# A change to a kernel

A Trainium2 kernel in raw Bass. Each change is traced through the code before it is run; then its result is given, and at the end why.

## The inputs

From the reference program:

~~~python
D_MODEL = 1024
BATCH = 1
SEQ = 512
DEPTH = 1
CTX_LEN = 256
GRID_W = 64
EXPAND = 2
D_INNER = EXPAND * D_MODEL
D_FOURIER = D_INNER // 4
FOURIER_GROUP = 64
N_FOURIER_GROUPS = D_FOURIER // FOURIER_GROUP
D_SSD = D_INNER - D_FOURIER
SSD_HEAD_DIM = 64
N_SSD_HEADS = D_SSD // SSD_HEAD_DIM
N_BC_GROUPS = 4
HEADS_PER_GROUP = N_SSD_HEADS // N_BC_GROUPS
D_STATE = 128
CONV_K = 3
CONV_CH = D_SSD + 2 * N_BC_GROUPS * D_STATE
CHUNK = 128
D_PROJ = 2 * D_FOURIER + D_SSD + CONV_CH + 2 * N_SSD_HEADS
PROJ_SPLITS = (D_FOURIER, 2 * D_FOURIER, 2 * D_FOURIER + D_SSD, 2 * D_FOURIER + D_SSD + CONV_CH)
EPS = 1e-6
DEPTH_2 = 2
HEAD_DIM = 64
HG_HEADS = 4
HG_WIDTH = HG_HEADS * HEAD_DIM
HG_CHUNK = 64
ATT_HEADS = 8
ATT_KV_HEADS = 2
ATT_WIDTH = ATT_HEADS * HEAD_DIM
ATT_KV_WIDTH = ATT_KV_HEADS * HEAD_DIM
WINDOW = 128
ROPE_THETA = 10000.0
SG_GROUPS = 4
SG_WIDTH = SG_GROUPS * HEAD_DIM
SG_CHUNK = 128
MIX_WIDTH = HG_WIDTH + ATT_WIDTH + SG_WIDTH
D_FF = 2816
N_NORMS = 8
def setup_inputs(seed=0):
    out = dict(first_inputs(seed))
    for name, value in second_inputs(seed + 1).items():
        if name != "x":
            out[name + "_2"] = value
    return out
def setup_inputs(seed=0):
    import zlib
    import numpy as np
    out = dict(_drawn_inputs(seed))
    spreads = {}
    factors = {'ctx': 8.0,
     'c_ctx': 8.0,
     'conv_b': 4.689,
     'd_skip': 4.04,
     'ssd_norm_w': 2.971,
     'b_fourier': 24.215,
     'attn_sinks_2': 8.0,
     'sg_ln_gain_2': 3.16,
     'hgrn_norm_gain_2': 3.584}
    for name, (base, spread) in spreads.items():
        noise = np.random.default_rng([zlib.crc32(name.encode()), seed]).standard_normal(out[name].shape)
        drawn = base * np.exp(spread * noise) if base else spread * noise
        out[name] = __import__('jax').numpy.asarray(drawn.astype(out[name].dtype))
    for name, factor in factors.items():
        out[name] = (out[name] * factor).astype(out[name].dtype)
    return out
~~~

## The kernel

This version passes the check below. Parts that the changes do not touch are left out, as marked.

~~~python
from contextlib import ExitStack
import numpy as np
import concourse.bass as bass
from concourse import mybir
F32 = mybir.dt.float32
F32R = mybir.dt.float32r
I32 = mybir.dt.int32
U8 = mybir.dt.uint8
ALU = mybir.AluOpType
ACT = mybir.ActivationFunctionType
AX = mybir.AxisListType
P = 128
SEQ = 512
# ... lines 14 to 67 left out
    bank, earlier, last, ring = [], [], {}, 0
# ... lines 69 to 92 left out
    def done(self, name, *keys, bank_of=None):
        s = self.sem(name)
        self.n[name] += 1
        for key in keys:
            assert (name, key) not in self.values, (name, key)
            self.values[name, key] = self.n[name]
        if bank_of is not None:
            self.freed[bank_of] = (name, self.n[name])
        return s, 1
    def after(self, name, key):
        if self.counted is None:
            return self.sem(name), 1
        return self.sem(name), self.counted[0][name, key]
# ... lines 106 to 110 left out
LEVELS = [1, 2, 4, 8, 16, 32, 64]
# ... lines 112 to 116 left out
def fixed_tables():
# ... lines 118 to 129 left out
    levels = np.zeros((P, len(LEVELS) + 1, P), np.float32)
    levels[:, 0] = p == f
    for n, b in enumerate(LEVELS):
        levels[:, n + 1] = (p // (2 * b) == f // (2 * b)) & (p % (2 * b) < b) & (f % (2 * b) >= b)
# ... lines 134 to 144 left out
    return table, levels.reshape(P, -1), dft_c, np.ascontiguousarray(dft_t.reshape(P, -1))
# ... lines 146 to 151 left out
def build(nc, a, out, counted, stages):
# ... lines 153 to 155 left out
    with ctx:
        ev = Events(nc, ctx, counted)
        done, after, bank_free = ev.done, ev.after, ev.bank_free
        base = -(-nc.sbuf_base // 32) * 32
        def at(name, offset, shape, dt=F32):
            return nc.alloc_sbuf_tensor_at(name, [P, *shape], dt, offset=base + offset)
        def loads(*names):
            return {n: ctx.enter_context(nc.semaphore(f"loaded_{n}")) for n in names}
        KB = 1024
# ... lines 165 to 172 left out
        DYN = CONST + 15 * KB
        table = at("table", CONST, [C_COLS])
        masks = at("masks", CONST + 5 * KB, [len(LEVELS) + 1, P], U8)
# ... lines 176 to 178 left out
        masks_f = at("masks_f", DYN + 28 * KB, [len(LEVELS) + 1, P])
        par2 = at("par2", CONST + 6 * KB, [DEPTH, P2_COLS])
        lower = at("lower", CONST + 6 * KB + 640, [DEPTH, 2, 2])
        small = at("small", CONST + 6 * KB + 704, [80])
        cos_t = at("cos_t", CONST + 7 * KB, [SEQ])
        sin_t = at("sin_t", CONST + 9 * KB, [SEQ])
        inv_rms = at("inv_rms", CONST + 11 * KB, [SEQ])
        sq_sum = at("sq_sum", CONST + 13 * KB, [SEQ])
        tmp = [at(f"tmp{i}", DYN + 88 * KB + 2 * KB * i, [SEQ]) for i in range(3)]
        SM = DYN + 94 * KB
        act_hi = at("act_hi", DYN, [FT, SEQ], F32R)
        act_lo = at("act_lo", DYN + 44 * KB, [FT, SEQ], F32R)
        y_dyn = at("y_dyn", DYN, [KT, SEQ])
        z = at("z", DYN, [IN_T, SEQ])
        mixpar = at("mixpar", DYN + 36 * KB, [M2_COLS])
        MX = DYN + 39 * KB
        gate_b = at("gate_b", MX, [2, SEQ])
        key_k = at("key_k", MX + 4 * KB, [2, SEQ])
        diff = at("diff", MX + 8 * KB, [2, SEQ])
        q_dec = at("q_dec", MX + 12 * KB, [2, SEQ])
        k_dec = at("k_dec", MX + 16 * KB, [2, SEQ])
        hg_att = at("hg_att", MX + 20 * KB, [4, SEQ])
        k_tok = at("k_tok", MX + 28 * KB, [2, 4, P])
        v_tok = at("v_tok", MX + 32 * KB, [2, 4, P])
        state = at("state", MX + 36 * KB, [3, 2, P])
# ... lines 204 to 209 stand in the diff
        mask_r = at("mask_r", MX + 22 * KB, [2 * P], F32R)
        ident_r = at("ident_r", MX + 23 * KB, [P], F32R)
        stat = [at(f"stat{i}", MX + 14 * KB + 64 * i, [7, 2]) for i in range(3)]
        ln_sq = at("ln_sq", MX + 44 * KB, [2, SEQ])
        sg_tok = ln_sq[:, :, :].rearrange("p g (n f) -> p (g n) f", f=2 * P)
        sg_w = at("sg_w", SM, [4, P])
        ctx_raw = at("ctx_raw", DYN + 56 * KB, [KT, CTX])
        ctx_hi = at("ctx_hi", DYN + 40 * KB, [KT, CTX], F32R)
        ctx_lo = at("ctx_lo", DYN + 48 * KB, [KT, CTX], F32R)
        x_sq = at("x_sq", DYN, [KT, SEQ])
        ctx_sq = at("ctx_sq", DYN + 16 * KB, [KT, CTX])
        x_scaled = at("x_scaled", DYN, [KT, SEQ])
        ctx_scaled = at("ctx_scaled", DYN + 64 * KB, [KT, CTX])
        x_tok = at("x_tok", DYN, [4, D_SSD])
        b_x = at("b_x", DYN + 24 * KB, [4, SEQ])
        c_x = at("c_x", DYN + 32 * KB, [4, SEQ])
        dt = [None, at("dt1", 91 * KB, [SEQ + CTX]), at("dt2", DYN + 91 * KB, [SEQ + CTX]), at("dt3", DYN + 88 * KB, [SEQ + CTX])]
        dt_raw = at("dt_raw", 88 * KB, [SEQ + CTX])
        ctx_tok = at("ctx_tok", DYN + 64 * KB, [2, D_SSD])
        ctx_b_tok = at("ctx_b_tok", DYN + 76 * KB, [2, 4 * P])
        conv = [at(f"conv{i}", DYN + (80 + 3 * i) * KB, [SEQ + CTX]) for i in range(2)]
        ctx_weighted = [at(f"ctx_weighted{i}", DYN + (80 + 3 * i) * KB, [2, GC]) for i in range(2)]
        cum = at("cum", CONST + 7 * KB, [SEQ + CTX])
# ... lines 233 to 281 left out
        bank = [banks[:, i] for i in range(8)]
# ... lines 283 to 397 left out
        def _(act):
# ... lines 399 to 449 left out
            def log_and_exp():
                act.preload_act_table_set("natural_log_exp_and_others")
            def inverse_root(*sums):
                for key, n, src, dst in sums:
                    act.wait_ge(*after("summed", key))
                    act.activation(dst, src, ACT.Ln, scale=1.0 / n, bias=eps).then_inc(*done("log", key))
                for key, n, src, dst in sums:
                    act.wait_ge(*after("log", key))
                    act.activation(dst, dst, ACT.Exp, scale=-0.5).then_inc(*done("inverse", key))
            def y_out(stage, q, k, y):
                log_and_exp()
# ... lines 461 to 471 left out
            def hgrn_gates(layer):
                act.wait_ge(*after("z", (layer, 3)))
                act.activation(gate_b[:, :, :], z[:, 2:4], ACT.Sigmoid)
                act.activation(key_k[:, :, :], z[:, 2:4], ACT.Sigmoid, scale=-1.0).then_inc(*done("hg_act", ("hg_sig", layer)))
            def hgrn_logs(layer):
                log_and_exp()
                act.wait_ge(*after("hg_step", ("hg_ln_in", layer)))
                act.activation(diff[:, :, :], diff[:, :, :], ACT.Ln)
                act.activation(q_dec[:, :, :], q_dec[:, :, :], ACT.Ln).then_inc(*done("hg_act", ("hg_ln", layer)))
            def hgrn_decays(layer, n):
                b = LEVELS[n - 1]
                act.wait_ge(*after("hg_diff", (layer, n)))
                d = diff[:, :, :].rearrange("p g (r s) -> p (g r) s", s=2 * b)
                act.activation(d[:, :, b:2 * b], d[:, :, b:2 * b], ACT.Exp)
                act.activation(d[:, :, 0:b], d[:, :, 0:b], ACT.Exp, scale=-1.0)\
                    .then_inc(*done("hg_exp", (layer, n)))
            def hgrn_chunk_decays(layer):
                act.wait_ge(*after("hg_diff", (layer, "end")))
                act.activation(diff[:, :, :], diff[:, :, :], ACT.Exp)
                act.activation(e_tot[:, :, :], tot[:, :, :], ACT.Exp)
                act.activation(gate_b[:, :, :], gate_b[:, :, :], ACT.Exp).then_inc(*done("hg_exp", (layer, "end")))
            def hgrn_tokens(layer):
                for g in range(2):
                    for name, b, tok in (("hg_kt", 4 + g, k_tok), ("hg_vt", 6 + g, v_tok)):
                        act.wait_ge(*after(name, (layer, g)))
                        act.activation(tok[:, g], bank[b].rearrange("p (n f) -> p n f", f=P), ACT.Copy)\
                            .then_inc(*done(name + "ok", (layer, g)))
            def hgrn_out(layer):
                for g in range(2):
                    act.wait_ge(*after("hg_o", (layer, g)))
# ... lines 502 to 510 stand in the diff
                    mix_high(layer, g, hg_o[:, g])
            def attention(layer):
                act.activation(ident_r[:], ident, ACT.Copy)
                act.activation(mask_r[:], table[:, C_AMASK:C_AMASK + 2 * P], ACT.Copy, scale=1.0 / SCALE)\
                    .then_inc(*done("att_exp", (layer, "mask")))
                act.wait_ge(*after("att_vt", layer))
                act.activation(va_tok[:, :, :], mix_bank[1][:].rearrange("p (n f) -> p n f", f=P), ACT.Copy)\
                    .then_inc(*done("att_vtok", layer))
                def exps(i):
                    w0 = P if i % 4 == 0 else 0
                    st, sc = stat[i % 3], scores[i % 3]
                    act.wait_ge(*after("att_shift", (layer, i)))
                    if i >= 3:
                        act.wait_ge(*after("att_turned", (layer, i - 3)))
                    for e in range(2):
                        act.activation(sc[:, e, w0:], bank[2 * (i % 2) + e][:, w0:2 * P], ACT.Exp, bias=st[:, 1, e:e + 1],
                                       scale=SCALE, accum_out=st[:, 3, e:e + 1])
                    act.activation(st[:, 4], st[:, 2], ACT.Exp).then_inc(*done("att_exp", (layer, i)))
                def turned(i):
                    k0 = 1 if i % 4 == 0 else 0
                    act.wait_ge(*after("att_turned", (layer, i)))
                    act.activation(probs_t[i % 2][:, :, k0:], turn_bank[i % 2][:].rearrange(
                        "p (e k f) -> p e k f", e=2, f=P)[:, :, k0:], ACT.Copy).then_inc(*done("att_pt", (layer, i)))
                def heads_out(t):
                    act.wait_ge(*after("att_o", (layer, t)))
                    mix_high(layer, 4 + t, mix_bank[t % 2][:])
                for i in range(16 + 2):
                    if i < 16:
# ... lines 539 to 549 stand in the diff
                act.activation(ln_sq[:, :, :], z[:, 10:12], ACT.Square).then_inc(*done("sg_act", ("ln_sq", layer)))
            def gating_tokens(layer):
                for g in range(2):
                    act.wait_ge(*after("sg_pe", ("sg_vt", (layer, g))))
                    act.activation(sg_tok[:, :, g * P:(g + 1) * P], acc[2 + g][:].rearrange("p (n f) -> p n f", f=P),
                                   ACT.Copy).then_inc(*done("sg_act", ("sg_tok", (layer, g))))
            def gating_high(layer):
                for g in range(2):
                    act.wait_ge(*after("mix_out", (layer, 2 + g)))
                    mix_high(layer, 2 + g, z[:, 8 + g])
            def first_block_act():
                act.dma_start(par1[:, :], a["par1"]).then_inc(ld["par1"], 16)
                load_tables()
                act.dma_start(h[:, :, :], a["x"].rearrange("p (k t) -> p k t", t=SEQ)).then_inc(ld["h"], 16)
                act.dma_start(ctx_raw[:, :, :], a["ctx"].rearrange("p (k t) -> p k t", t=CTX)).then_inc(ld["ctx"], 16)
                act.dma_start(dft_c[:, :], a["dft_c"]).then_inc(ld["dft_c"], 16)
                act.wait_ge(ld["par1"], 16)
                act.activation(c_silu[:, :, :], par1[:, P1_C:P1_C + 2 * KT].rearrange("p (k c) -> p k c", c=2), ACT.Silu)\
                    .then_inc(*done("c_silu", 0))
                act.wait_ge(*after("c_silu", 0))
                act.activation(c_parts[:, :, 0:2], c_silu[:, :, :], ACT.Copy).then_inc(*done("c_silu", "high"))
                log_and_exp()
                def ada_high(u):
# ... lines 573 to 600 left out
                inverse_root(("x", D, norm_bank[:], inv_rms[:]), ("ctx", D, mix_bank[0][:, 0:CTX], sq_sum[:, 0:CTX]))
# ... lines 602 to 661 left out
                for v in range(-6, HEADS):
# ... lines 663 to 691 left out
                    if v in SUM_SLOTS:
                        gs = SUM_SLOTS.index(v)
                        inverse_root((("ssd", gs), 3 * P, bank[3], tmp[0][:]))
                    if g < GROUPS and j == 5:
                        act.wait_ge(*after("zs", 3 * g + 2))
                        act.activation(zs[:, 3 * g:3 * g + 3], zs[:, 3 * g:3 * g + 3], ACT.Silu).then_inc(*done("zs_silu", g))
                        log_and_exp()
                group_squares(GROUPS - 1)
                high_parts(units_at("out1", 0) + SLOTS)
                for t in range(KT, MIX_T):
                    if t == MIX_T - 3:
                        inverse_root((("ssd", GROUPS - 1), 3 * P, bank[3], tmp[0][:]))
                    mix1_high_part(t)
                act.dma_start(h[:, :, :], a["x"].rearrange("p (k t) -> p k t", t=SEQ)).then_inc(ld["x_again"], 16)
                for m in range(KT):
# ... lines 707 to 709 left out
                    if m == 3:
                        turn_angles()
                        log_and_exp()
# ... lines 713 to 742 left out
            def step_sizes():
                log_and_exp()
# ... lines 745 to 805 left out
            for layer in range(DEPTH):
                for s in range(4):
                    q = (layer, s)
                    if s == 3:
                        act.dma_start(ple_raw[:, :, :], a["ple"][layer].rearrange("p (k t) -> p k t", t=SEQ))\
                            .then_inc(ld[f"ple{layer}"], 16)
                    norm_in(q, par2[:, layer, P2_NORM + 16 * s:P2_NORM + 16 * s + KT])
                    high_parts(units_to(q) + SLOTS + 3)
                    inverse_root((("pre", q), D, norm_bank[:], inv_rms[:]))
                    high_parts(units_to(q) + SLOTS + 4)
                    if s in (0, 2):
                        gu = ("gu", layer, s // 2)
                        for j in range(FT):
                            tile_ready(gu, 2 * j + 1, KT)
                            act.wait_ge(*after("gate_scaled", (q, j)))
                            act.activation(tmp[0][:], tmp[0][:], ACT.Silu).then_inc(*done("silu", (q, j)))
                            act.wait_ge(*after("act_formed", (q, j)))
                            act.activation(act_hi[:, j], tmp[1][:], ACT.Copy).then_inc(*done("act_high", (q, j)))
                            if j == 0:
                                high_parts(units_to(q) + SLOTS + 5)
                        y_out(("down", layer, s // 2), q, FT, y_over_x)
                    elif s == 1:
                        act.dma_start(mixpar[:, :], a["mixpar"][layer]).then_inc(ld[f"mix{layer}"], 16)
                        def projected(m):
                            tile_ready(("in2", layer), m, KT)
                        for m in range(4):
                            projected(m)
# ... lines 833 to 857 stand in the diff
                        for m in range(KT):
                            tile_ready(("gate", layer), m, KT)
                            if m == 3:
                                act.wait_ge(ld[f"ple{layer}"], 16)
                                act.activation(ple_hi[:, :, :], ple_raw[:, :, :], ACT.Copy)\
                                    .then_inc(*done("ple_high", layer))
                            act.wait_ge(*after("gate2_scaled", (layer, m)))
                            act.activation(y_dyn[:, m], tmp[m % 2][:], ACT.Sigmoid)\
                                .then_inc(*done("gate2", (layer, m)))
                        log_and_exp()
                        for m in range(KT):
                            tile_ready(("proj", layer), m, PLE_T)
                            act.wait_ge(*after("y_formed", (q, m)))
                            squares("y_sq", q, m, y_dyn[:, m])
                        inverse_halves(("post", q))
            high_parts(units)
        @block.vector
        def _(v):
            def sq_add(name, q, k):
                if k == KT - 1 and name != "h_sq":
                    return
                v.wait_ge(*after(name, (q, k)))
                if 0 < k < KT - (name != "h_sq"):
# ... lines 881 to 915 left out
            def hgrn_clear(layer):
                v.memset(hg_att[:, :, :], 0.0)
                v.memset(k_dec[:, :, :], 0.0)
                v.memset(state[:, :, :, :], 0.0).then_inc(*done("hg_step", ("hg_cleared", layer)))
            def hgrn_gates(layer):
                v.wait_ge(*after("hg_act", ("hg_sig", layer)))
                for g in range(2):
                    floor, rest = lower[:, layer, g, 0:1], lower[:, layer, g, 1:2]
                    v.tensor_scalar(key_k[:, g], key_k[:, g], rest, None, ALU.mult)
                    v.tensor_scalar(gate_b[:, g], gate_b[:, g], rest, floor, ALU.mult, ALU.add)\
                        .then_inc(*done("hg_step", ("hg_gate", (layer, g))))
                v.wait_ge(*after("hg_step", ("hg_gate", (layer, 1))))
                v.tensor_scalar(diff[:, :, :], gate_b[:, :, :], 2.0 ** -60, None, ALU.max)
                v.tensor_scalar(q_dec[:, :, :], gate_b[:, :, :], 2.0 ** 60, 1.0, ALU.mult, ALU.min)\
                    .then_inc(*done("hg_step", ("hg_ln_in", layer)))
            def hgrn_cumulate(layer):
                v.wait_ge(*after("hg_act", ("hg_ln", layer)))
                v.tensor_tensor(diff[:, :, :], diff[:, :, :], q_dec[:, :, :], ALU.add)\
                    .then_inc(*done("hg_step", ("hg_log", layer)))
                v.wait_ge(*after("hg_step", ("hg_log", layer)))
                for g in range(2):
                    for n in range(4):
                        c = slice(n * P, (n + 1) * P)
                        v.tensor_tensor_scan(gate_b[:, g, c], diff[:, g, c], diff[:, g, c], 0.0,
                                             ALU.add, ALU.bypass).then_inc(*done("hg_cum", (layer, g, n)))
                v.wait_ge(*after("hg_cum", (layer, 1, 3)))
                b4 = gate_b[:, :, :].rearrange("p g (n f) -> p g n f", f=P)
                v.tensor_copy(tot[:, :, :], b4[:, :, :, P - 1]).then_inc(*done("hg_step", ("hg_tot", layer)))
                hgrn_diffs(layer, 1)
            def hgrn_diffs(layer, n):
                b = LEVELS[n - 1]
                src = gate_b[:, :, :].rearrange("p g (r s) -> p (g r) s", s=2 * b)
                dst = diff[:, :, :].rearrange("p g (r s) -> p (g r) s", s=2 * b)
                v.tensor_tensor(dst, src, src[:, :, b - 1:b].broadcast_to([P, SEQ // b, 2 * b]), ALU.subtract)\
                    .then_inc(*done("hg_diff", (layer, n)))
            def hgrn_masked(layer, n):
                v.wait_ge(*after("hg_scores", (layer, n)))
                if n:
                    v.wait_ge(*after("hg_masked", (layer, n - 1, 3)))
                else:
                    v.wait_ge(*after("hg_step", ("hg_cleared", layer)))
                m = masks[:, n].unsqueeze(1).broadcast_to([P, 4, P])
                for e in range(4):
                    v.copy_predicated(hg_att[:, e].rearrange("p (n f) -> p n f", f=P), m,
                                      bank[4 + e].rearrange("p (n f) -> p n f", f=P))\
# ... lines 961 to 970 stand in the diff
                qd, kd = halves(q_dec[:, :, :]), halves(k_dec[:, :, :])
                v.tensor_tensor(qd[:, :, b:], qs[:, :, b:], d[:, :, b:], ALU.mult)
                v.tensor_tensor(kd[:, :, 0:b], ks[:, :, 0:b], d[:, :, 0:b], ALU.mult)\
                    .then_inc(*done("hg_dec", (layer, n)))
                v.wait_ge(*after("hg_dec", (layer, n)))
                if n < len(LEVELS):
                    hgrn_diffs(layer, n + 1)
                else:
                    v.tensor_tensor(diff[:, :, :].rearrange("p g (n f) -> p (g n) f", f=P),
# ... lines 980 to 986 stand in the diff
                v.tensor_tensor(k_dec[:, :, :], key_k[:, :, :], diff[:, :, :], ALU.mult)
                v.tensor_tensor(q_dec[:, :, :], z[:, 0:2], gate_b[:, :, :], ALU.mult)\
                    .then_inc(*done("hg_dec", (layer, "end")))
                hgrn_masked(layer, len(LEVELS))
            def hgrn_states(layer):
                for g in range(2):
                    v.wait_ge(*after("hg_kv", (layer, g)))
                    for n in range(3):
                        for e in range(2):
                            s = slice(64 * e, 64 * e + 64)
                            kv = bank[4 + g][s, n * P + 64 * e:n * P + 64 * e + 64]
                            if n == 0:
                                v.tensor_copy(state[s, 0, g, s], kv).then_inc(*done("hg_state", (layer, g, n, e)))
                            else:
                                v.wait_ge(*after("hg_state", (layer, g, n - 1, e)))
                                v.scalar_tensor_tensor(state[s, n, g, s], state[s, n - 1, g, s],
                                                       e_tot[s, g, n:n + 1], kv, ALU.mult, ALU.add)\
                                    .then_inc(*done("hg_state", (layer, g, n, e)))
            def hgrn_out(layer):
# ... lines 1006 to 1012 stand in the diff
                    v.wait_ge(*after("hg_step", ("hg_normed", (layer, g))))
                    v.scalar_tensor_tensor(hg_o[:, g], hg_o[:, g], par2[:, layer, P2_HG:P2_HG + 1], z[:, 6 + g],
                                           ALU.mult, ALU.mult).then_inc(*done("mix_out", (layer, g)))
            def attention(layer):
                def rotate(i):
                    zi = z[:, 12 if i == 0 else 13 + i]
                    v.wait_ge(*after("att_rot", (layer, i)))
                    if i:
                        v.wait_ge(*after("att_roped", (layer, i - 1)))
                    v.tensor_tensor(tmp[0][:], zi, cos_t[:], ALU.mult)
                    v.tensor_tensor(tmp[1][:], rot_bank[i], sin_t[:], ALU.mult)\
                        .then_inc(*done("att_roped", ("att_rot_terms", (layer, i))))
                    v.wait_ge(*after("att_roped", ("att_rot_terms", (layer, i))))
                    v.tensor_tensor(zi, tmp[0][:], tmp[1][:], ALU.add).then_inc(*done("att_roped", (layer, i)))
                def shifts(i):
                    t, w0 = i // 4, P if i % 4 == 0 else 0
                    st = stat[i % 3]
                    sink = par2[:, layer, P2_SINK + 2 * t:P2_SINK + 2 * t + 2]
                    v.wait_ge(*after("att_scores", (layer, i)))
                    if i >= 3:
                        v.wait_ge(*after("att_turned", (layer, i - 3)))
                    v.tensor_reduce(st[:, 0], banks[:, 2 * (i % 2):2 * (i % 2) + 2, w0:2 * P], AX.X, ALU.max)\
                        .then_inc(*done("att_shift", ("att_max", (layer, i))))
                    v.wait_ge(*after("att_shift", ("att_max", (layer, i))))
                    v.scalar_tensor_tensor(st[:, 1], st[:, 0], -SCALE, sink, ALU.mult, ALU.min)\
                        .then_inc(*done("att_shift", ("att_max2", (layer, i))))
                    v.wait_ge(*after("att_shift", ("att_max2", (layer, i))))
                    v.tensor_tensor(st[:, 2], st[:, 1], sink, ALU.subtract).then_inc(*done("att_shift", (layer, i)))
                def probabilities(i):
                    st = stat[i % 3]
                    v.wait_ge(*after("att_exp", (layer, i)))
                    v.tensor_tensor(st[:, 5], st[:, 3], st[:, 4], ALU.add).then_inc(*done("att_probs", ("att_den", (layer, i))))
                    v.wait_ge(*after("att_probs", ("att_den", (layer, i))))
                    v.reciprocal(st[:, 6], st[:, 5]).then_inc(*done("att_probs", (layer, i)))
                rotate(0)
                rotate(1)
                for i in range(16 + 3):
                    if i < 16:
                        shifts(i)
                    if i < 3:
# ... lines 1053 to 1058 stand in the diff
                        mix_low(layer, 4 + (i - 6) // 4, mix_bank[(i - 6) // 4 % 2][:])
            def gating_center(layer):
                v.wait_ge(*after("sg_pe", ("ln_mean", layer)))
                v.scalar_tensor_tensor(z[:, 10:12], acc[2][:].unsqueeze(1).broadcast_to([P, 2, SEQ]), -1.0 / (2 * P),
                                       z[:, 10:12], ALU.mult, ALU.add).then_inc(*done("sg_step", ("ln_x", layer)))
            def gating_scale(layer):
                v.wait_ge(ld[f"mix{layer}"], 16)
                tri = table[:, C_TRI:C_TRI + P].unsqueeze(1).broadcast_to([P, 4, P])
                v.tensor_tensor(sg_w[:, :, :], mixpar[:, M2_SGW:M2_COLS].rearrange("p (g t) -> p g t", t=P), tri,
                                ALU.mult).then_inc(*done("sg_step", ("sg_w", layer)))
                v.wait_ge(*after("inverse", (layer, "ln")))
                for g in range(2):
                    v.scalar_tensor_tensor(z[:, 10 + g], z[:, 10 + g], par2[:, layer, P2_LN + g:P2_LN + g + 1], tmp[2][:],
                                           ALU.mult, ALU.mult).then_inc(*done("sg_step", ("ln_out", (layer, g))))
            def gating_out(layer):
                for g in range(2):
                    v.wait_ge(*after("sg_pe", ("sg_mixed", (layer, g))))
                    bias = mixpar[:, M2_SGB + g * P:M2_SGB + (g + 1) * P].unsqueeze(1).broadcast_to([P, 4, P])
                    v.tensor_tensor(z[:, 10 + g].rearrange("p (n f) -> p n f", f=P),
                                    acc[2 + g][:].rearrange("p (n f) -> p n f", f=P), bias, ALU.add)\
                        .then_inc(*done("sg_step", ("sg_biased", (layer, g))))
                    v.wait_ge(*after("sg_step", ("sg_biased", (layer, g))))
                    v.tensor_tensor(z[:, 8 + g], z[:, 8 + g], z[:, 10 + g], ALU.mult)\
# ... lines 1082 to 1424 left out
            for layer in range(DEPTH):
                for s in range(4):
# ... lines 1427 to 1442 left out
                            v.wait_ge(*after("product", (gu, 2 * j + 1)))
                            v.tensor_tensor(tmp[2][:], acc[acc_of[t + 1]][:], inv_rms[:], ALU.mult)\
                                .then_inc(*done("up_scaled", (q, j), bank_of=t + 1))
                            v.wait_ge(*after("up_scaled", (q, j)))
                            v.wait_ge(*after("silu", (q, j)))
                            v.tensor_tensor(tmp[1][:], tmp[0][:], tmp[2][:], ALU.mult)\
                                .then_inc(*done("act_formed", (q, j)))
                            v.wait_ge(*after("act_high", (q, j)))
                            v.tensor_tensor(act_lo[:, j], tmp[1][:], act_hi[:, j].bitcast(F32), ALU.subtract)\
                                .then_inc(*done("act_low", (q, j)))
                        for m in range(KT):
                            sq_add("y_sq", q, m)
                    elif s == 1:
                        def projected(m):
                            t = first_tile["in2", layer] + m
                            v.wait_ge(*after("product", (("in2", layer), m)))
                            v.tensor_tensor(z[:, m], acc[acc_of[t]][:], inv_rms[:], ALU.mult)\
                                .then_inc(*done("z", (layer, m), bank_of=t))
                        for m in range(4):
                            projected(m)
                        hgrn_gates(layer)
                        projected(4)
                        hgrn_cumulate(layer)
# ... lines 1466 to 1482 stand in the diff
                            sq_add("y_sq", q, m)
                    else:
                        for m in range(KT):
                            t = first_tile["gate", layer] + m
                            v.wait_ge(*after("product", (("gate", layer), m)))
                            if m >= 2:
                                v.wait_ge(*after("gate2", (layer, m - 2)))
                            v.tensor_tensor(tmp[m % 2][:], acc[acc_of[t]][:], inv_rms[:], ALU.mult)\
                                .then_inc(*done("gate2_scaled", (layer, m), bank_of=t))
                            if m == 4:
                                v.wait_ge(*after("ple_high", layer))
                                v.tensor_tensor(ple_lo[:, :, :], ple_raw[:, :, :], ple_hi[:, :, :].bitcast(F32),
                                                ALU.subtract).then_inc(*done("ple_low", layer))
                        for m in range(KT):
                            t = first_tile["proj", layer] + m
                            v.wait_ge(*after("product", (("proj", layer), m)))
                            v.wait_ge(*after("gate2", (layer, m)))
                            v.tensor_tensor(y_dyn[:, m], y_dyn[:, m], acc[acc_of[t]][:], ALU.mult)\
                                .then_inc(*done("y_formed", (q, m), bank_of=t))
                            if m:
                                sq_add("y_sq", q, m - 1)
                        sq_add("y_sq", q, KT - 1)
# ... lines 1505 to 1507 left out
        def _(pe):
# ... lines 1509 to 1576 left out
                    for e, s in enumerate(halves):
                        pe.matmul(bank[4 + e][:, 0:HALF], ones, sq_sum[:, s], start=True, stop=False)
                    for e, s in enumerate(halves):
                        pe.wait_ge(*after(name, (q, KT - 1, e)))
                        pe.matmul(bank[4 + e][:, 0:HALF], ones, tmp[1 + (KT - 1) % 2][:, s], start=False, stop=True)\
                            .then_inc(*done("summed", (key, e)))
            def turn(dst, src):
                for n in range(4):
                    mm = pe.transpose(dst[:, n * P:(n + 1) * P], src[:, n * P:(n + 1) * P], ident)
                return mm
            def hgrn_scores(layer, n):
                if n == 0:
                    pe.wait_ge(*after("hg_step", ("hg_gate", (layer, 1))))
                    pe.wait_ge(*after("z", (layer, LEADS)))
                else:
                    pe.wait_ge(*after("hg_dec", (layer, n)))
                    pe.wait_ge(*after("hg_masked", (layer, n - 1, 3)))
                qs, ks = (z[:, 0:2], key_k[:, :, :]) if n == 0 else (q_dec[:, :, :], k_dec[:, :, :])
                for g in range(2):
                    for c in range(4):
                        cs = slice(c * P, (c + 1) * P)
                        for e in range(2):
                            s = slice(64 * e, 64 * e + 64)
# ... lines 1600 to 1608 stand in the diff
                    for g in range(2):
                        turn(bank[4 + g], k_dec[:, g]).then_inc(*done("hg_kt", (layer, g)))
                        turn(bank[6 + g], z[:, 4 + g]).then_inc(*done("hg_vt", (layer, g)))
                elif m == 6 + levels:
                    for g in range(2):
                        pe.wait_ge(*after("hg_ktok", (layer, g)))
                        pe.wait_ge(*after("hg_vtok", (layer, g)))
                        for n in range(3):
                            mm = pe.matmul(bank[4 + g][:, n * P:(n + 1) * P], k_tok[:, g, n], v_tok[:, g, n],
                                           start=True, stop=True)
                        mm.then_inc(*done("hg_kv", (layer, g)))
                elif m == 7 + levels:
                    for g in range(2):
                        pe.wait_ge(*after("hg_state", (layer, g, 2, 1)))
                        for n in range(4):
                            cs = slice(n * P, (n + 1) * P)
                            if n:
                                pe.matmul(bank[6 + g][:, cs], state[:, n - 1, g], q_dec[:, g, cs], start=True,
                                          stop=False, skip_group_check=True)
                            for e in range(2):
                                s = slice(64 * e, 64 * e + 64)
                                mm = pe.matmul(bank[6 + g][s, cs], v_tok[:, g, n, s], hg_att[:, 2 * g + e, cs],
                                               start=(n == 0), stop=True, skip_group_check=True)
                        mm.then_inc(*done("hg_o", (layer, g)))
                elif m == 8 + levels:
                    for g in range(2):
                        sum_features((layer, "hg", g), after("hg_act", ("hg_o_sq", (layer, g))), bank[4 + g], [diff[:, g]], blk64)
            def attention(layer):
                for i in range(5):
# ... lines 1638 to 1641 left out
                    elif i == 2:
                        pe.wait_ge(*after("inverse", (layer, "hg", 1)))
                    elif i == 4:
                        pe.wait_ge(*after("hg_act", ("hg_o_copied", (layer, 1))))
# ... lines 1646 to 2077 left out
~~~

## The check

Each version is built for the chip and then run in the instruction-level simulator with its race detector on. The run must end, and the outputs must be finite and agree with the reference within bounds. A version can fail by a data race, a semaphore race, a deadlock, NaN or inf, wrong values, a read of memory that it has not written, or a refusal by the build. The simulator fills memory that was never written with NaN and refuses most reads of bytes that still belong to an earlier tile.

## Change 1, to the kernel above

~~~diff
--- before.py
+++ after.py
@@ -204,6 +204,7 @@
         tot = at("tot", MX + 48 * KB, [2, 4])
         e_tot = at("e_tot", MX + 48 * KB + 32, [2, 4])
         hg_o = at("hg_o", MX + 40 * KB, [2, SEQ])
+        hg_inverse = at("hg_inverse", MX + 28 * KB, [2, SEQ])
         va_tok = at("va_tok", MX, [4, P])
         scores = [at(f"scores{i}", MX + 2 * KB * (8 + i), [2, 2 * P]) for i in range(3)]
         probs_t = [at(f"probs_t{i}", MX + 2 * KB * (3 + i), [2, 2, P]) for i in range(2)]
@@ -502,9 +503,7 @@
                     act.activation(hg_o[:, g], bank[6 + g], ACT.Copy).then_inc(*done("hg_act", ("hg_o_copied", (layer, g))))
                     act.activation(diff[:, g], bank[6 + g], ACT.Square).then_inc(*done("hg_act", ("hg_o_sq", (layer, g))))
             def hgrn_norm(layer):
-                inverse_root(*(((layer, "hg", g), 64, bank[4 + g], k_dec[:, g]) for g in range(2)))
-                act.activation(z[:, 6:8], z[:, 6:8], ACT.Sigmoid).then_inc(*done("hg_act", ("hg_out_gate", layer)))
-                log_and_exp()
+                inverse_root(*(((layer, "hg", g), 64, bank[4 + g], hg_inverse[:, g]) for g in range(2)))
             def hgrn_high(layer):
                 for g in range(2):
                     act.wait_ge(*after("mix_out", (layer, g)))
@@ -539,11 +538,14 @@
                         exps(i)
                     if 1 <= i <= 16:
                         turned(i - 1)
+                    if i == 2:
+                        hgrn_high(layer)
                     if i >= 5 and (i - 5) % 4 == 0:
                         heads_out((i - 5) // 4)
             def gating_gelu(layer):
                 act.wait_ge(*after("z", (layer, 11)))
                 act.activation(z[:, 8:12], z[:, 8:12], ACT.Gelu_apprx_tanh).then_inc(*done("sg_act", ("gelu", layer)))
+                act.activation(z[:, 6:8], z[:, 6:8], ACT.Sigmoid).then_inc(*done("hg_act", ("hg_out_gate", layer)))
                 log_and_exp()
             def gating_squares(layer):
                 act.wait_ge(*after("sg_step", ("ln_x", layer)))
@@ -833,25 +835,28 @@
                         hgrn_gates(layer)
                         projected(4)
                         hgrn_logs(layer)
-                        for n in range(1, len(LEVELS) + 1):
+                        hgrn_decays(layer, 1)
+                        projected(5)
+                        for n in range(2, len(LEVELS)):
+                            projected(4 + n)
                             hgrn_decays(layer, n)
-                            projected(4 + n)
-                        hgrn_chunk_decays(layer)
+                        projected(11)
                         gating_gelu(layer)
+                        hgrn_decays(layer, len(LEVELS))
                         projected(12)
                         gating_squares(layer)
                         projected(13)
-                        hgrn_tokens(layer)
+                        hgrn_chunk_decays(layer)
                         inverse_root(((layer, "ln"), 2 * P, acc[3][:], tmp[2][:]))
                         projected(14)
+                        hgrn_tokens(layer)
                         projected(15)
-                        hgrn_out(layer)
                         gating_tokens(layer)
                         projected(16)
+                        hgrn_out(layer)
+                        projected(17)
                         hgrn_norm(layer)
-                        projected(17)
                         gating_high(layer)
-                        hgrn_high(layer)
                         attention(layer)
                         y_out(("out2", layer), q, KT, y_dyn)
                     else:
@@ -961,10 +966,10 @@
                         .then_inc(*done("hg_masked", (layer, n, e)))
             def hgrn_level(layer, n):
                 b = LEVELS[n - 1]
-                if n == 1:
-                    v.wait_ge(*after("hg_step", ("hg_cleared", layer)))
+                hgrn_masked(layer, n - 1)
+                if n == len(LEVELS):
+                    gating_center(layer)
                 v.wait_ge(*after("hg_exp", (layer, n)))
-                v.wait_ge(*after("hg_scores", (layer, n - 1)))
                 def halves(x):
                     return x.rearrange("p g (r s) -> p (g r) s", s=2 * b)
                 d, qs, ks = halves(diff[:, :, :]), halves(z[:, 0:2]), halves(key_k[:, :, :])
@@ -980,7 +985,6 @@
                                     tot[:, :, :].rearrange("p g n -> p (g n)").unsqueeze(2).broadcast_to([P, 8, P]),
                                     gate_b[:, :, :].rearrange("p g (n f) -> p (g n) f", f=P), ALU.subtract)\
                         .then_inc(*done("hg_diff", (layer, "end")))
-                hgrn_masked(layer, n - 1)
             def hgrn_chunk(layer):
                 v.wait_ge(*after("hg_exp", (layer, "end")))
                 v.wait_ge(*after("hg_scores", (layer, len(LEVELS))))
@@ -1006,7 +1010,7 @@
                 for g in range(2):
                     v.wait_ge(*after("inverse", (layer, "hg", g)))
                     v.wait_ge(*after("hg_act", ("hg_o_copied", (layer, g))))
-                    v.tensor_tensor(hg_o[:, g], hg_o[:, g], k_dec[:, g], ALU.mult)\
+                    v.tensor_tensor(hg_o[:, g], hg_o[:, g], hg_inverse[:, g], ALU.mult)\
                         .then_inc(*done("hg_step", ("hg_normed", (layer, g))))
                     if g == 0:
                         v.wait_ge(*after("hg_act", ("hg_out_gate", layer)))
@@ -1053,6 +1057,8 @@
                         rotate(2 + i)
                     if 1 <= i <= 16:
                         probabilities(i - 1)
+                    if i == 1:
+                        hgrn_out(layer)
                     if 3 <= i < 7:
                         mix_low(layer, i - 3, hg_o[:, i - 3] if i < 5 else z[:, 8 + i - 5])
                     if i >= 6 and (i - 6) % 4 == 0:
@@ -1466,17 +1472,16 @@
                         projected(5)
                         for n in range(1, len(LEVELS) + 1):
                             hgrn_level(layer, n)
-                            projected(5 + n)
+                            if n == 1:
+                                projected(6)
+                            projected(6 + n)
                         hgrn_chunk(layer)
-                        gating_center(layer)
-                        projected(13)
+                        projected(14)
                         gating_scale(layer)
-                        projected(14)
+                        projected(15)
                         hgrn_states(layer)
-                        projected(15)
                         projected(16)
                         gating_out(layer)
-                        hgrn_out(layer)
                         projected(17)
                         attention(layer)
                         for m in range(KT):
@@ -1600,9 +1605,9 @@
                             mm = pe.matmul(bank[4 + 2 * g + e][:, cs], ks[s, g, cs], qs[s, g, cs], start=True, stop=True)
                 mm.then_inc(*done("hg_scores", (layer, n)))
             def hgrn_step(layer, m):
-                levels = len(LEVELS) + 1
-                if 5 <= m < 5 + levels:
-                    hgrn_scores(layer, m - 5)
+                levels = len(LEVELS) + 2
+                if m == 5 or 6 < m < 5 + levels:
+                    hgrn_scores(layer, 0 if m == 5 else m - 6)
                 elif m == 5 + levels:
                     pe.wait_ge(*after("hg_dec", (layer, "end")))
                     pe.wait_ge(*after("hg_masked", (layer, len(LEVELS), 3)))
~~~

### Trace

1. The hunks in order.
- `hg_inverse` is new at `MX + 28 KB`, [2,512] F32, 4096 bytes.
- `hgrn_norm` writes its inverse there instead of in `k_dec`, and loses the Sigmoid and a table preload.
- ACT `attention` gains `hgrn_high` at i == 2.
- `gating_gelu` gains the Sigmoid on `z[:, 6:8]`.
- The ACT schedule of decays, gelu, tokens and outputs is reordered.
- Vector `hgrn_level` calls `hgrn_masked(n-1)` first, and `gating_center` at n = 7. The old `hg_cleared` and `hg_scores` waits and the trailing call go.
- Vector `hgrn_out` reads `hg_inverse` and moves into attention at i == 1.
- The Vector tile schedule shifts by one.
- PE `hgrn_step` shifts: `levels` is 9 and m = 6 is empty.

2. Who else owns `MX+28..32 KB`? `k_tok` [2,4,128] is 4 KB at exactly that place, and `v_tok` starts at 32. The last reader of `k_tok` is the `hg_kv` matmul, now at m = 15. `inverse_root` waits `after("summed", key)`, produced at m = 17. The Trainium skill's TensorE page says matmuls complete in program order, so the `k_tok` reads are finished. In attention, `probs_t` covers 6..10, `stat` 14, `scores` 16..22, `mask_r` and `ident_r` 22..23.5, and `va_tok` 0..2. None reaches 28, while old `k_dec` (16..20) lies under `scores0` and `scores1`. The move matches the later `hgrn_out`. The Ln writes `dst` before Exp reads it, with a wait on `log`, so nothing unwritten is read.

3. Does the dropped wait on `hg_cleared` matter? `hgrn_level(1)` now opens with `hgrn_masked(0)`, whose `else` branch waits `hg_cleared`. Its first line waits `hg_scores(n-1)`, which also protects `q_dec` and `k_dec` from being overwritten while PE reads them. Both waits are still ahead of the multiplies.

4. PE index run with `levels` = 9. m = 5 gives scores 0; m = 6 misses every branch; m = 7 gives scores 1; m = 10 scores 4; m = 13 scores 7; m = 14 the turns; 15 `hg_kv`; 16 `hg_o`; 17 the sums. The tiles run 0..17 (18 tiles of 2 KB fill `z` to 36 KB), so the last step has a tile. The calling loop is left out.

5. Vector run: z5; level 1 (scores 0 from m = 5, exp 1, dec 1, diffs 2); z6, z7; level 2 (scores 1 from m = 7, which waits dec 1 and masked 0); z8. Middle: level 4 needs scores 3 from m = 9, which waits dec 3 and masked 2, then z10. Level 6 is followed by z12, level 7 by z13, the chunk by z14. Each PE step m waits for a level finished before z(m), and each level waits for a step no later than the tile already taken. No loop appears.

6. ACT run: decays 1, tile 5, tile 6, decays 2, up to tile 10, decays 6, tile 11, gelu, decays 7, tile 12, squares, tile 13, chunk decays. Gelu waits z11, taken after level 5, whose exp 5 was issued earlier. Decays 7 waits diffs 7 from level 6, before z12. Even if tile 12's product needs ACT's call for tile 12, decays 7 does not depend on it. Chunk decays wait diff end from level 7, whose exp 7 precedes.

7. Can `gating_center` inside level 7 block? It waits `ln_mean`, and dec 7 now lies behind it; PE's scores 7 at m = 13 wait dec 7. A PE `ln_mean` issued after step 13 would close a cycle. The PE line is left out. In the passing code `gating_center` stands after `projected(12)` and before `projected(13)`, and ACT's gelu stands just before tile 12, which fits m = 12, though this is not proof. At m = 12 the scores 6 wait dec 6, met before z12, and gelu precedes decays 7, so `ln_mean` can then run. The printed lines show no cycle.

8. `z[:, 10:12]` and `acc[2]`, `acc[3]`: centre, squares, inverse, scale keep their chain through `ln_x`, `ln_sq`, `summed` and `inverse`. `gating_scale` moves from before z14 to after z14, and `sg_vt` is consumed by ACT after tile 15 in both versions. Its PE line is left out.

9. Tail: ACT's inverse for `ln` comes after chunk decays, before tile 14. Tokens wait `hg_kt` at m = 14, which needs the chunk and masked 7, both before z14. `hg_kv` at 15 precedes Vector's states after z15. `hg_o` at 16 precedes ACT `hgrn_out` after tile 16, and the sums at 17 wait `hg_o_sq`. `hgrn_norm` follows tile 17. All forward.

10. Out gate: Sigmoid on `z[:, 6:8]` follows the wait on z11, a later count than z7 on the same Vector-incremented semaphore. `hgrn_out` still waits `hg_out_gate`. `hg_act` is incremented by ACT alone, so reordered keys take their values in issue order. The following `log_and_exp()` restores the table preload, and the ScalarE page warns only of a function missing from the active set, with loads normally placed by the compiler.

11. Attention ordering: Vector i = 1 runs shifts 1, rotate 3, probabilities 0, then `hgrn_out`. ACT i = 2 runs exps 2, turned 1, then `hgrn_high`. Turned 1 needs probabilities 1, at Vector i = 2, which needs exps 1 and does not need `hgrn_high`. Vector's `mix_low(0)` at i = 3 follows shifts 3, which need scores 3 and `att_turned` 0. ACT reaches `hgrn_high` without any i = 3 work. PE's `i == 2` wait needs `inverse` of group 1, which `hgrn_norm` issues before attention.

12. Memory in attention: `hg_o` (40..44 KB) is untouched by scores, probabilities or `stat`. `stat` over `q_dec` is written by Vector after `att_scores`, later on PE than `hg_o`. `probs_t1` over `diff` is written by ACT after the sums were waited. `mask_r` over `hg_att` likewise. `hgrn_out` touches SBUF only, so no PSUM bank is added.

13. Weighing: no printed line gives a race or an unwritten read. The riskiest access is the write of `hg_inverse` over `k_tok`, closed by the `summed` wait. The remaining doubt is a hang through the unprinted place of `ln_mean`. The forecast is a pass.

Verdict before the run: it passes the check (chance of passing: 80 in 100).

### Result

The version passed the check. It also gave the right result on a Trainium2 chip.

## Why change 1 passed

A near version read memory that it had not written, or went out of bounds:

~~~text
RuntimeError: Attempt to read data for sbuf tensor k_dec_81 (id: 38) accessed memory that's potentially conflicting with
  - scores0_90 (line 161, 
~~~

From that version to this one:

~~~diff
--- before.py
+++ after.py
@@ -205,4 +205,5 @@
         e_tot = at("e_tot", MX + 48 * KB + 32, [2, 4])
         hg_o = at("hg_o", MX + 40 * KB, [2, SEQ])
+        hg_inverse = at("hg_inverse", MX + 28 * KB, [2, SEQ])
         va_tok = at("va_tok", MX, [4, P])
         scores = [at(f"scores{i}", MX + 2 * KB * (8 + i), [2, 2 * P]) for i in range(3)]
@@ -503,5 +504,5 @@
                     act.activation(diff[:, g], bank[6 + g], ACT.Square).then_inc(*done("hg_act", ("hg_o_sq", (layer, g))))
             def hgrn_norm(layer):
-                inverse_root(*(((layer, "hg", g), 64, bank[4 + g], k_dec[:, g]) for g in range(2)))
+                inverse_root(*(((layer, "hg", g), 64, bank[4 + g], hg_inverse[:, g]) for g in range(2)))
             def hgrn_high(layer):
                 for g in range(2):
@@ -1010,5 +1011,5 @@
                     v.wait_ge(*after("inverse", (layer, "hg", g)))
                     v.wait_ge(*after("hg_act", ("hg_o_copied", (layer, g))))
-                    v.tensor_tensor(hg_o[:, g], hg_o[:, g], k_dec[:, g], ALU.mult)\
+                    v.tensor_tensor(hg_o[:, g], hg_o[:, g], hg_inverse[:, g], ALU.mult)\
                         .then_inc(*done("hg_step", ("hg_normed", (layer, g))))
                     if g == 0:
~~~

The weakest place is the group-norm inverse, which must now survive into attention. The change moves Vector's `hgrn_out` from before `attention` to inside its loop at `i == 1`, after `probabilities(0)`. That call waits `att_exp` of tile 0, so ACT has already written `scores[0]`.

`scores0` lies at `MX + 16 KB` for 2 KB, exactly the bytes of `k_dec[:, 0]`; `scores1` covers `k_dec[:, 1]`. The near version kept the inverse in `k_dec`, so the `hg_o` multiply read bytes that now belonged to `scores0`. The message names this pair, `k_dec_81` and `scores0_90`, and the differing lines only replace `k_dec` by `hg_inverse`. The kernel before the change was safe because Vector finished `hgrn_out` before its first `shifts`, on which ACT's exponentials wait.

`hg_inverse = at("hg_inverse", MX + 28 * KB, [2, SEQ])` takes 28 to 32 KB, which no printed attention buffer reaches. Its former owner `k_tok` is last read by the `hg_kv` matmuls. ACT's first write there follows `after("summed", key)`, from a later PE matmul, and the Trainium skill's TensorE page says matmuls complete in program order.

The rule, that live ranges sharing bytes must not overlap, comes from the code's addresses and the message.

The trace in hindsight. Step 2 decided it: `k_tok` is dead before the inverse is written, `probs_t` (6 to 10 KB), `scores` (16 to 22 KB) and `mask_r` with `ident_r` (22 to 23.5 KB) miss 28 KB, and `k_dec` lies under `scores0` and `scores1`. It did not spell out that a `k_dec` read at `i == 1` would certainly come after the write of `scores0`, since `probabilities(0)` waits `att_exp`.

Steps 4 and 7 rested on left-out PE lines, the calling loop and the place of `ln_mean`, and step 7 inferred that place from the older schedule; step 8 left `sg_vt` open. The pass shows no hang from `ln_mean` and no detected fault at `sg_vt`, and the chip run gave the right result.

To carry over. When a consumer is moved into a later phase, compare the byte range of each operand it reads with the buffers that phase writes before it. When the operand gets a new home, find the old owner's last reader and the wait that follows it.
